# A change to a kernel

A Trainium2 kernel in raw Bass. Each change is traced through the code before it is run; then its result is given, and at the end why.

## The inputs

From the reference program:

~~~python
D_MODEL = 1024
BATCH = 1
SEQ = 512
DEPTH = 2
CHUNK = 64
EPS = 1e-6
PLE_DIM = 256
D_FF = 2816
FFN_RES = 0.5
N_EVEN = (DEPTH + 1) // 2
N_ODD = DEPTH // 2
GLA_HEADS = 4
GLA_V = D_MODEL // 2
GLA_DV = GLA_V // GLA_HEADS
GLA_QK = GLA_V // 2
GLA_DK = GLA_QK // GLA_HEADS
GLA_RANK = 16
GLA_GATE_TEMP = 16.0
LRU_WIDTH = D_MODEL // 2
LRU_BLOCKS = 8
LRU_BW = LRU_WIDTH // LRU_BLOCKS
CONV_W = 4
LRU_C = 8.0
MIX0_SPLITS = [int(c) for c in np.cumsum([GLA_QK, GLA_QK, GLA_V, GLA_V, GLA_RANK, LRU_WIDTH])]
MIX0_COLS = 2 * GLA_QK + 2 * GLA_V + GLA_RANK + 2 * LRU_WIDTH
MIX0_OUT = GLA_V + LRU_WIDTH
HG_DK = 128
HG_HEADS = D_MODEL // HG_DK
HG_DV = 128
HG_K = HG_HEADS * HG_DK
HG_V = HG_HEADS * HG_DV
MIX1_SPLITS = [HG_K, 2 * HG_K, 2 * HG_K + HG_V]
MIX1_COLS = 2 * HG_K + 2 * HG_V
MLA_HEADS = 8
QK_NOPE_DIM = 64
QK_ROPE_DIM = 32
V_HEAD_DIM = 64
Q_LORA_RANK = 256
KV_LORA_RANK = 128
QK_HEAD_DIM = QK_NOPE_DIM + QK_ROPE_DIM
D_ATTN = MLA_HEADS * V_HEAD_DIM
def setup_inputs(seed=0):
    out = dict(first_inputs(seed))
    for name, value in second_inputs(seed + 1).items():
        if name != "x":
            out[name + "_2"] = value
    return out
def setup_inputs(seed=0):
    import zlib
    import numpy as np
    out = dict(_drawn_inputs(seed))
    spreads = {}
    factors = {'ple_norm': 4.833,
     'gla_gate_bias': 3.187,
     'gla_head_norm': 2.734,
     'lru_conv_b': 2.976,
     'lru_ba': 8.0,
     'lru_bx': 8.0,
     'hgrn_lb_logits': 8.0,
     'hgrn_head_norm': 2.746,
     'norm2_w_2': 2.731,
     'b_ada_2': 3.376,
     'q_a_norm_w_2': 8.0,
     'kv_a_norm_w_2': 8.0,
     'q_nope_norm_w_2': 8.0,
     'q_pe_norm_w_2': 8.0,
     'k_nope_norm_w_2': 8.0,
     'k_pe_norm_w_2': 8.0,
     'conv_b_2': 8.0,
     'd_skip_2': 3.068,
     'ssd_norm_w_2': 4.032}
    for name, (base, spread) in spreads.items():
        noise = np.random.default_rng([zlib.crc32(name.encode()), seed]).standard_normal(out[name].shape)
        drawn = base * np.exp(spread * noise) if base else spread * noise
        out[name] = __import__('jax').numpy.asarray(drawn.astype(out[name].dtype))
    for name, factor in factors.items():
        out[name] = (out[name] * factor).astype(out[name].dtype)
    return out
~~~

## The kernel

This version passes the check below. Parts that the changes do not touch are left out, as marked.

~~~python
import numpy as np
from contextlib import ExitStack
import concourse.bass as bass
from concourse import mybir
F32 = mybir.dt.float32
F32R = mybir.dt.float32r
I32 = mybir.dt.int32
ALU = mybir.AluOpType
ACT = mybir.ActivationFunctionType
AX = mybir.AxisListType
MUL, ADD, SUB, MAX, MIN = ALU.mult, ALU.add, ALU.subtract, ALU.max, ALU.min
D, S, NF, FT, EPS = 1024, 512, 2816, 22, 1e-6
# ... lines 13 to 25 left out
        assert key in self.value, key
class Issued:
    def __init__(self, engine, inst):
        self.engine, self.inst = engine, inst
    def then_inc(self, sig, key, by=1):
        sig.count(key, by)
        self.engine.prev = (sig, key)
        if self.inst is not None:
            self.inst.then_inc(sig.sem, by)
class Engine:
    def __init__(self, e):
        self.e, self.seen, self.prev, self.side = e, {}, None, []
    def wait_ge(self, sig, key):
        if self.e is None:
            return
        v = sig.value[key]
        if self.seen.get(sig.sem.name, 0) < v:
            self.seen[sig.sem.name] = v
            self.e.wait_ge(sig.sem, v)
# ... lines 45 to 49 left out
    def dma(self, dst, src):
        return self.issue(lambda e: e.dma_start(dst, src))
# ... lines 52 to 62 left out
    def f(self, out, in_, func, **kw):
        return self.issue(lambda e: e.activation(out, in_, func, **kw))
class Vector(Engine):
# ... lines 66 to 71 left out
    def stt(self, out, a, s, b, op0, op1):
        return self.issue(lambda e: e.scalar_tensor_tensor(out=out, in0=a, scalar=s, in1=b, op0=op0, op1=op1))
    def copy(self, out, a):
        return self.issue(lambda e: e.tensor_copy(out, a))
# ... lines 76 to 88 left out
class Tensor(Engine):
    def mm(self, out, l, r, start=True, stop=True):
        return self.issue(lambda e: e.matmul(out, l, r, start=start, stop=stop, skip_group_check=True))
    def tr(self, out, in_, ident):
        return self.issue(lambda e: e.transpose(out, in_, ident))
# ... lines 94 to 104 left out
STAGES = [("ffn", 0, 0), ("mix0",), ("ffn", 0, 1), ("ple", 0), ("ffn", 1, 0), ("mix1",), ("ffn", 1, 1),
# ... lines 106 to 117 left out
def build(nc, I, out):
    with ExitStack() as ctx:
# ... lines 120 to 141 left out
        identr, _ = sb("ident", [128, 128], F32R)
        ident = identr[:, :].bitcast(F32)
# ... lines 144 to 148 left out
        R, _ = sb("R", [128, S])
# ... lines 150 to 184 left out
        vec_in, misc_in, stored = [signal(f"vec_in{i}") for i in range(3)], signal("misc_in"), signal("stored")
        used = signal("weights_used")
        formed = signal("pe_formed")
        hi_split, lo_split, ada_summed = signal("hi_split"), signal("lo_split"), signal("ada_summed")
        emptied = [Emptied(ctx.enter_context(nc.semaphore(f"emptied{i}"))) for i in range(8)]
        hi_part, squared, curved = signal("hi_part"), signal("squared"), signal("curved")
        lo_part, x_new, summed, worked = signal("lo_part"), signal("x_new"), signal("summed"), signal("worked")
# ... lines 192 to 203 left out
        def wide(key, name, W, c0, n, first=0, k0=0, kt=8):
# ... lines 205 to 335 left out
        for name, key in (("q_nope", 'q_nope_norm_w_2'), ("k_nope", 'k_nope_norm_w_2')):
            vec(name, 2, n=2, pieces=[((0, 2, 0, 64), I[key]), ((0, 2, 64, 128), I[key])])
        for name, key in (("dt_bias", 'dt_bias_2'), ("a_log", 'a_log_2'), ("d_skip", 'd_skip_2')):
            vec(name, 2, n=2, pieces=[((0, 2, 32, 40), I[key])])
        def vectors(queue, tile):
            for i, (t, dst, src) in enumerate(vec_moves):
                if t == tile:
                    last = i == 0 or all(m[0] != tile for m in vec_moves[i + 1:]) and tile != 1
                    queue.dma(dst, src).then_inc(vec_in[0 if i == 0 else 1 if tile == 0 else 2], "all" if last else ("part", i), 16)
# ... lines 345 to 356 left out
        od = out[0].rearrange("(b p) d -> p b d", p=128)
# ... lines 358 to 364 left out
            def take(self, key, hold=False, freed=None):
                while self.turn % 8 in self.held:
                    self.turn += 1
                b = self.turn % 8
                self.turn += 1
                bank_of[key] = b
                if b in self.kept:
                    self.pe.wait_ge(*self.kept[b])
                if freed is None:
                    emptied[b].expect(key)
                self.kept[b] = freed or (emptied[b], key)
                if hold:
                    self.held.add(b)
                return psum[b]
            def drop(self, key):
                self.held.discard(bank_of[key])
        def ps(key):
            return psum[bank_of.get(key, 0)]
        def left(key):
            return emptied[bank_of.get(key, 0)]
        def left_of(key):
            return (left(key), key)
        def pe_program(e):
# ... lines 388 to 390 left out
            def step(g):
                if g in ada_due:
# ... lines 393 to 396 left out
                    pe.tr(b[:, 128:256], adab[:, 128:256], ident[:, :]).then_inc(formed, ("ada", i))
# ... lines 398 to 406 left out
            def freed(s, name):
                if name[0] == "out":
                    return (x_new, (s, name[1]))
                if s[0] == "ffn2" and name[0] == "w3":
                    return (worked, (s, "gv", name[1]))
            def begin(s, names, ah, al, key, ks=range(8)):
                bs = []
                for k in ks:
                    a_h, a_l = tile(ah, k), tile(al, k)
                    for i, n in enumerate(names):
# ... lines 417 to 424 left out
                        done = pe.three(b[:, :], hi[:, k, :], lo[:, k, :], a_h, a_l, k == ks[0], k == ks[-1])
                        if k == ks[-1]:
# ... lines 427 to 443 left out
            def by_token(s, name, first, key, w=512):
                bs = [banks.take((s, name, "tok", first, t), True) for t in range(4)]
                for q in range(4):
# ... lines 447 to 449 left out
                    for t, b in enumerate(bs):
                        r = slice(128 * t, 128 * t + 128)
# ... lines 452 to 461 left out
            def means(key, src, last=None):
                b = banks.take(key)
                n = len(src) - 1
                for k in range(4):
                    for i, a in enumerate(src):
                        done = pe.mm(b[:, k:k + 1], a[:, 128 * k:128 * k + 128], last if i and last is not None else ones[:, 0:1], i == 0, i == n)
                done.then_inc(formed, key)
            def along(key, v, hold=False):
                b = banks.take(key, hold)
                for k in range(4):
                    done = pe.tr(b[:, 128 * k:128 * k + 128], v[:, k:k + 1].to_broadcast([128, 128]), ident[:, :])
                done.then_inc(formed, key)
            def token_means(s):
                if s[0] in DEFERRED:
                    b = banks.take(("tm", s))
                    pe.wait_ge(summed, (s, 7))
                    for k in range(4):
                        done = pe.tr(b[:, 128 * k:128 * k + 128], acc[:, 128 * k:128 * k + 128], ident[:, :])
# ... lines 480 to 484 left out
            def entered(s):
                bs = [banks.take((s, "T", "tok", 0, t), True) for t in range(4)]
                row = banks.take((s, "row"), True)
                for q in range(4):
# ... lines 489 to 491 left out
                    for t, b in enumerate(bs):
                        r = slice(128 * t, 128 * t + 128)
# ... lines 494 to 509 left out
            def opened(s, names):
# ... lines 511 to 516 left out
                for k in range(8):
# ... lines 518 to 530 left out
                    if k == 3:
                        b = banks.take((s, "c"))
                        pe.wait_ge(worked, (s, "shift"))
                        pe.tr(b[:, 0:128], adab[:, 0:128], ident[:, :])
                        pe.tr(b[:, 128:256], adab[:, 128:256], ident[:, :]).then_inc(formed, (s, "c"))
            def enter(s):
                if s is None or s[0] == "final":
                    return
                names = FIRST[s[0]]
                if s[0] in DEFERRED:
                    if s[0] == "ple":
                        praw = ar[:, 24:26, :].rearrange("p a n -> p (a n)").rearrange("p (b c) -> p b c", b=4)
                        pe.wait_ge(misc_in, (s, "in"))
                        for c in range(2):
                            b = banks.take((s, "pt", c), freed=(lo_part, (s, "p", c)))
                            for j in range(4):
                                done = pe.tr(b[:, 128 * j:128 * j + 128], praw[:, j, 128 * c:128 * c + 128], ident[:, :])
                            done.then_inc(formed, (s, "pt", c))
                    begin(s, names[:2], hh, hl, (s, "h"))
                    if s == STAGES[0]:
# ... lines 551 to 564 left out
                        if at == (0, 2):
                            token_means(s)
                        if at == (1, 1):
                            pe.wait_ge(pooled, ("rtok", s))
                            along(("al", s), rtok)
                else:
                    opened(s, names)
            def output():
                for t in range(8):
                    while t not in shown:
                        yield 1
# ... lines 576 to 584 stand in the diff
                for j in range(11):
                    for w in ("w1", "w3"):
                        for a in range(2):
                            product(s, (w, 2 * j + a), hh, hl, (s, "h"))
                if nxt is None:
                    chain = pe.beside(output())
                for m in range(4):
                    bs = [banks.take((s, "o", 2 * m + a), hold=True, freed=(x_new, (s, 2 * m + a))) for a in range(2)]
                    for k0, kt in ((0, 8), (8, 8), (16, 6)):
                        for a in range(2):
# ... lines 595 to 605 left out
                            if k0 == 16 and nxt is None:
                                shown.append(2 * m + a)
                enter(nxt)
                if nxt is None:
# ... lines 610 to 616 left out
            def ple(s, nxt):
# ... lines 618 to 620 left out
                def project(t):
# ... lines 622 to 624 left out
                    for k in range(2):
                        operand((s, "p"), k)
                        r = slice(128 * t, 128 * t + 128)
# ... lines 628 to 649 left out
            def mix0(s, nxt):
# ... lines 651 to 659 left out
                def decay():
# ... lines 661 to 667 left out
                    for t in range(2):
                        b = banks.take((s, "kt", t))
                        pe.wait_ge(worked, (s, "kd"))
                        for k in range(4):
                            done = pe.tr(b[:, 128 * k:128 * k + 128], A(18 + t)[:, 128 * k:128 * k + 128], ident[:, :])
# ... lines 673 to 688 left out
                def states(j):
# ... lines 690 to 692 left out
                    for i in range(2):
                        for h, b in enumerate(bs):
                            r = slice(64 * h, 64 * h + 64)
# ... lines 696 to 698 left out
                def frames(j):
# ... lines 700 to 702 left out
                    for i in range(2):
                        for d in range(4 * j, 4 * j + 4):
                            h0 = 64 * (d % 2)
                            c = 256 * (d // 2 % 2) + 128 * i
                            for q, b in enumerate(bs):
                                r = slice(64 * q, 64 * q + 64)
# ... lines 709 to 712 left out
                def turn(hd):
                    b = banks.take((s, "tt", hd))
                    pe.wait_ge(*left_of((s, "o", 1, 1)))
                    for k in range(4):
                        done = pe.tr(b[:, 128 * k:128 * k + 128], A(22 + k)[:, 128 * hd:128 * hd + 128], ident[:, :])
# ... lines 718 to 1087 left out
            def constants():
# ... lines 1089 to 1091 left out
                pe.tr(b[:, 0:128], V[:, 0, :], ident[:, :])
                pe.tr(b[:, 128:256], V[:, 1, :], ident[:, :])
                pe.tr(b[:, 256:384], V[:, 2, :], ident[:, :]).then_inc(formed, "vt12")
# ... lines 1095 to 1105 left out
            pe.wait_ge(curved, "ident")
            pe.wait_ge(pooled, "consts")
            for _ in range(4):
                pe.mm(bs[0][:, 0:128], ident[:, :], ones[:, :])
            for k in range(4):
                pe.wait_ge(x_in[k], "all")
                for t, b in enumerate(bs):
                    done = pe.tr(b[:, 128 * k:128 * k + 128], xs_in[:, k, 128 * t:128 * t + 128], ident[:, :])
# ... lines 1114 to 1118 left out
            pe.tr(b[:, 0:32], V[0:32, 0, :], ident[0:32, 0:32]).then_inc(formed, "vt0")
            b = banks.take("awake", freed=arrived(1))
            for _ in range(14):
                pe.mm(b[:, 0:128], ident[:, :], ones[:, :])
            con = constants()
            enter(STAGES[0])
            pe.beside(con)
            for i, s in enumerate(STAGES):
# ... lines 1127 to 1129 left out
        def act_program(e):
# ... lines 1131 to 1134 left out
            def step(g):
                while at[0] < len(mms) and at[0] <= g + 2:
# ... lines 1137 to 1142 left out
                    act.f(hi, src, ACT.Copy).then_inc(hi_split, i)
# ... lines 1144 to 1157 left out
            def square(s, t):
                act.wait_ge(*((x_new, (BEFORE[s], t)) if s in BEFORE else arrived(t)))
# ... lines 1160 to 1170 left out
            def norm_tile(s, t):
                name, i = {"ffn": lambda: ("ffn_norm", 16 * s[1] + 8 * s[2]), "mix0": lambda: ("mix_norm", 0),
                           "mix1": lambda: ("mix_norm", 8), "ple": lambda: ("ple_norm", 8 * s[1])}[s[0]]()
                act.wait_ge(*((x_new, (BEFORE[s], t)) if s in BEFORE else arrived(t)))
                if BEFORE.get(s, ("",))[0] == "ple":
                    act.wait_ge(used, G_of[(BEFORE[s], "gate", 7)])
                act.f(hh[:, t, :], x[:, t, :], ACT.Copy, scale=col(name, i + t)).then_inc(hi_part, (s, "h", t))
            def gained(nxt, t):
                s = normed_by(nxt)
                act.wait_ge(x_new, (BEFORE[nxt], t))
# ... lines 1181 to 1183 left out
                act.f(hh[:, t, :], x[:, t, :], ACT.Copy, scale=G[:, t:t + 1]).then_inc(hi_part, (s, "h0", t))
            def after(nxt, t):
                if nxt is None:
# ... lines 1187 to 1190 left out
                elif t < 7:
# ... lines 1192 to 1196 left out
            def squares(nxt, t):
                if nxt is None:
                    return
                square(nxt, t)
            def modulated(s, sh, t):
                bufs = [T1[0], T1[1], T3[0], T3[1]]
# ... lines 1203 to 1209 left out
                act.f(hh[:, t, :], bufs[t % 4][:, :], ACT.Identity, bias=mod[:, o + t:o + t + 1]).then_inc(hi_part, (s, "h", t))
# ... lines 1211 to 1218 left out
            def enter(s):
                if s is None or s[0] == "final":
                    return
                names = FIRST[s[0]]
                if s[0] in DEFERRED:
                    begin(s, names[:2])
                    if s == STAGES[0]:
# ... lines 1226 to 1229 left out
                    if s[0] == "ple":
# ... lines 1231 to 1234 left out
                        for c in range(4):
                            r = slice(512 * c, 512 * c + 512)
                            act.f(wh4[:, r], wraw[:, r], ACT.Copy).then_inc(hi_part, (s, "pw", c))
                        for c in range(2):
                            act.wait_ge(formed, (s, "pt", c))
                            act.f(ch[:, c, :], ps((s, "pt", c))[:, :], ACT.Copy).then_inc(hi_part, (s, "p", c))
# ... lines 1241 to 1243 left out
                    act.f(R[:, :], ps(("al", s))[:, :], ACT.Copy).then_inc(left(("al", s)), ("al", s))
# ... lines 1245 to 1248 left out
                begin(s, names)
                for t in range(8):
                    if t == 5:
                        step(G_of[(s, "w1", 1)])
                    modulated(s, 3, t)
                act.f(R[:, :], ps(("al", s))[:, :], ACT.Copy).then_inc(left(("al", s)), ("al", s))
            def output():
                bufs = [T1[0], T1[1], T3[0], T3[1], sq[0], sq[1], acc, R]
                for t in range(8):
                    while t not in shown:
# ... lines 1259 to 1265 stand in the diff
            def ffn(s, nxt):
                for j in range(11):
                    for a in range(2):
                        t = 2 * j + a
                        product(s, "w1", t)
                        if s[0] == "ffn":
                            act.wait_ge(*left_of((s, "w1", t)))
                            act.f(T1[a][:, :], T1[a][:, :], ACT.Silu).then_inc(curved, (s, "g", t))
                        elif j == 0:
                            act.wait_ge(*left_of((s, "w1", t)))
# ... lines 1276 to 1281 left out
                    for a in range(2):
# ... lines 1283 to 1285 left out
                        act.f(uh[:, t, :], T3[a][:, :], ACT.Copy).then_inc(hi_part, (s, "u", t))
                if nxt is None:
                    chain = act.beside(output())
                for m in range(4):
                    for k0 in (0, 8, 16):
                        for a in range(2):
                            step(G_of[(s, "w2", k0, 2 * m + a)])
                            act.advance()
                            if k0 == 16:
                                after(nxt, 2 * m + a)
                                if nxt is None:
                                    shown.append(2 * m + a)
                enter(nxt)
                if nxt is None:
# ... lines 1300 to 1326 left out
            def final(s, nxt):
                entered(nxt)
                act.wait_ge(formed, ("al", s))
                act.f(R[:, :], ps(("al", s))[:, :], ACT.Copy).then_inc(left(("al", s)), ("al", s))
            def part(key, src, dst):
                act.f(dst, src, ACT.Copy).then_inc(hi_part, key)
            def mix0(s, nxt):
                Gc = sm[:, 0:16].rearrange("p (j c) -> p j c", j=2)
                kdt = A(8, 2).rearrange("p a n -> p (a n)").rearrange("p (b n) -> p b n", b=4)
                bufs = [T1[0], T1[1], T3[0], T3[1]]
                for n in (("lr", 0), ("k", 0), ("k", 1)):
                    product(s, *n)
                def decay():
# ... lines 1340 to 1359 left out
                    for t in range(2):
                        act.wait_ge(formed, (s, "kt", t))
                        act.f(kdt[:, :, 128 * t:128 * t + 128], ps((s, "kt", t))[:, :].rearrange("p (b n) -> p b n", b=4),
                              ACT.Copy).then_inc(left((s, "kt", t)), (s, "kt", t))
# ... lines 1364 to 1366 left out
                def lru():
# ... lines 1368 to 1374 left out
                    def decays(t0):
# ... lines 1376 to 1380 left out
                        for t in (t0, t0 + 1):
                            act.wait_ge(curved, (s, "a", t))
                            act.f(A(30 + t), A(30 + t), ACT.Tanh, scale=clam[:, t:t + 1]).then_inc(curved, (s, "th", t))
                            act.f(bufs[t][:, :], A(ga[t]), ACT.Square).then_inc(curved, (s, "a2", t))
# ... lines 1385 to 1527 left out
            def mix2(s, nxt):
# ... lines 1529 to 1535 left out
                def convolved(t):
# ... lines 1537 to 1540 left out
                    act.f(T3[t % 2][:, :], ps((s, "xb", t))[:, :], ACT.Copy).then_inc(left((s, "xb", t)), (s, "xb", t))
                act.wait_ge(formed, (s, "row"))
                act.f(A(12)[:, 0:424], ps((s, "row"))[:, 0:424], ACT.Copy).then_inc(left((s, "row")), (s, "row"))
# ... lines 1544 to 1546 left out
                for c in (2, 0, 1):
                    act.wait_ge(formed, (s, "tt", c))
                    scale = col("q_a", 2 * l + c) if c < 2 else col("kv_a", l)
                    act.f(ch[:, c, :], ps((s, "tt", c))[:, :], ACT.Copy, scale=scale).then_inc(hi_part, (s, "a", c))
# ... lines 1551 to 1560 left out
                for k in range(4):
# ... lines 1562 to 1566 left out
                    act.f(vt[:, k, :], ps((s, "v", k))[:, :], ACT.Copy, scale=rv[:, k:k + 1]).then_inc(left((s, "v", k)), (s, "v", k))
# ... lines 1568 to 1580 left out
                def gate(t):
# ... lines 1582 to 1584 left out
                    act.f(A(24 + t), ps((s, "z", t))[:, :], ACT.Copy).then_inc(left((s, "z", t)), (s, "z", t))
                step(G_of[(s, "qu", 0)])
                for k in range(4):
# ... lines 1588 to 1591 left out
                    act.f(Qt[:, k, 0:384], ps((s, "qu", 0, k))[:, 0:384], ACT.Copy).then_inc(left((s, "qu", 0, k)), (s, "qu", 0, k))
# ... lines 1593 to 1602 left out
                act.f(T1[1][64:96, :], ps((s, "kpe"))[64:96, :], ACT.Copy).then_inc(curved, (s, "kpe"))
                act.f(A(11)[64:96, :], ps((s, "kpe"))[64:96, :], ACT.Copy).then_inc(left((s, "kpe")), (s, "kpe"))
# ... lines 1605 to 1610 left out
                def heads_turned(hd):
# ... lines 1612 to 1615 left out
                    act.f(T1[1][0:64, :], ps(key)[0:64, :], ACT.Copy, scale=kq[0:64, :]).then_inc(curved, key)
                    act.f(A(11)[0:64, :], ps(key)[64:128, :], ACT.Copy, scale=kq[64:128, :]).then_inc(left(key), key)
# ... lines 1618 to 1631 left out
                def turn(hd):
                    for k in (0, 1, 2):
# ... lines 1634 to 1637 left out
                        act.f(PT(hd, k), ps(key)[:, 0:256 if k == 2 else 512], ACT.Copy).then_inc(left(key), key)
                def values(j):
                    key = (s, "val", j)
                    act.wait_ge(formed, key)
                    act.f(Kt[:, :, 128 * j:128 * j + 128], ps(key)[:, :].rearrange(tok4, b=4), ACT.Copy).then_inc(left(key), key)
                def mixed(k):
                    if k < 3:
                        act.wait_ge(formed, (s, "qt", 7))
                        act.f(mixed_h[k].rearrange(tok4, b=4), Kt[:, :, 128 * k:128 * k + 128], ACT.Copy).then_inc(hi_part, (s, "c", k))
# ... lines 1647 to 1653 left out
                def states():
# ... lines 1655 to 1662 left out
                    def turned(t):
                        act.wait_ge(formed, (s, "xt", t))
                        act.f(Bt[t - 4], ps((s, "xt", t))[:, :], ACT.Copy).then_inc(left((s, "xt", t)), (s, "xt", t))
# ... lines 1666 to 1689 left out
                    act.f(hl[:, 6, :], A(43), ACT.Copy).then_inc(hi_part, (s, "ad"))
# ... lines 1691 to 1748 left out
            def constants():
# ... lines 1750 to 1773 left out
                act.f(turns[:, 0, :, :], angle, ACT.Sin, scale=0.5).then_inc(curved, "half")
# ... lines 1775 to 1777 left out
            act.wait_ge(pooled, "ident")
            act.f(identr[:, :], ident0, ACT.Copy).then_inc(curved, "ident")
# ... lines 1780 to 1782 left out
            act.f(above[:, :], above0, ACT.Copy).then_inc(curved, "above")
            def copied(t):
                act.wait_ge(formed, ("xin", t))
                act.f(x[:, t, :], ps(("xin", t))[:, :], ACT.Copy).then_inc(curved, ("xin", t))
            def split(g, half):
                hi, _, src, key = slices(g, half)
                act.wait_ge(*((raw_in[0], 0) if half else (first_in, "all")))
                act.f(hi, src, ACT.Copy).then_inc(hi_split, key)
# ... lines 1791 to 1816 left out
        def dve_program(e):
# ... lines 1818 to 1820 left out
            def shifted(g, some=None):
# ... lines 1822 to 1826 left out
                for t in rows:
                    k = first + t
                    shift = mod[:, 48 * s[1] + o + k:48 * s[1] + o + k + 1]
                    if k == 0:
# ... lines 1831 to 1833 left out
                        elif s[1]:
                            dve.wait_ge(formed, (("ffn2", 0), "c"))
                        dve.ts(adab[:, 0:w], src[:, t, 0:w], shift, MUL).then_inc(worked, (s, "shift", 0))
                    else:
                        dve.own()
                        dve.stt(adab[:, 0:w], src[:, t, 0:w], shift, adab[:, 0:w], MUL,
                                ADD).then_inc(worked, (s, "shift", k) if k < 7 else (s, "shift"))
            def step(g):
# ... lines 1842 to 1848 left out
                while at[0] < len(order):
# ... lines 1850 to 1857 left out
                    else:
# ... lines 1859 to 1865 left out
                        for t in range(1, 8):
                            dve.own()
                            dve.stt(adab[:, 0:256], src[:, t, :], c_act[:, t:t + 1], adab[:, 0:256], MUL,
# ... lines 1869 to 1883 left out
            def add_square(s, t):
# ... lines 1885 to 1887 left out
                if s[0] == "final":
# ... lines 1889 to 1891 left out
                    dve.stt(T1[0][:, :], sq[t % 2][:, :], f2[:, t:t + 1], T1[0][:, :], MUL, ADD).then_inc(summed, (s, "f2", t))
                dve.own()
                if t == 1:
                    e = EPS / 128 if s[0] in DEFERRED else EPS * D / 128
                    dve.stt(acc[:, :], acc[:, :], e, sq[1][:, :], ADD, ADD).then_inc(summed, (s, 1))
# ... lines 1897 to 1899 left out
            def norm_tile(s, t):
# ... lines 1901 to 1903 left out
                dve.stt(hl[:, t, :], x[:, t, :], col(name, i + t), hh[:, t, :].bitcast(F32), MUL, SUB).then_inc(lo_part, (s, "h", t))
            def gained(nxt, t):
                s = normed_by(nxt)
                dve.wait_ge(hi_part, (s, "h0", t))
                dve.stt(hl[:, t, :], x[:, t, :], G[:, t:t + 1], hh[:, t, :].bitcast(F32), MUL, SUB).then_inc(lo_part, (s, "h0", t))
            def after(nxt, t):
                if nxt is None:
# ... lines 1911 to 1916 left out
            def gains(s, name, sc):
                l = s[1]
                dve.wait_ge(worked, ("mod", 47))
                return dve.stt(G[:, :], mod[:, 48 * l + 8 * sc:48 * l + 8 * sc + 8], 1.0, cols(name, 8 * l, 8), ADD, MUL)
            def modulated(s, sh, r, key=None):
                bufs = [T1[0], T1[1], T3[0], T3[1]]
                at_sh = 48 * s[1] + 8 * sh
                def low(t):
                    dve.wait_ge(hi_part, (s, "h", t))
                    dve.stt(hl[:, t, :], bufs[t % 4][:, :], mod[:, at_sh + t:at_sh + t + 1], hh[:, t, :].bitcast(F32), ADD,
                            SUB).then_inc(lo_part, (s, "h", t))
                for t in range(8):
                    if t > 3:
                        dve.wait_ge(lo_part, (s, "h", t - 4))
                    o = dve.stt(bufs[t % 4][:, :], x[:, t, :], G[:, t:t + 1], r, MUL, MUL)
# ... lines 1932 to 1949 left out
            def token_roots(s):
# ... lines 1951 to 1953 left out
                else:
                    dve.copy(tk, ps(("tm", s))[:, 0:4]).then_inc(left(("tm", s)), ("tm", s))
            def enter(s):
                if s is None or s[0] == "final":
                    return
                names = FIRST[s[0]]
                if s[0] in DEFERRED:
                    begin(s, names[:2])
                    if s[0] == "ple":
# ... lines 1963 to 1965 left out
                        for c in range(4):
                            r = slice(512 * c, 512 * c + 512)
# ... lines 1968 to 1972 left out
                    if s == STAGES[0]:
# ... lines 1974 to 1978 left out
                    if s == STAGES[0]:
# ... lines 1980 to 1987 left out
                dve.wait_ge(formed, (s, "c"))
                dve.rsum(t8[4][:, 0:2], ps((s, "c"))[:, 0:256].rearrange("p (a n) -> p a n", a=2)).then_inc(left((s, "c")), (s, "c"))
                dve.wait_ge(formed, ("al", s))
                for t in modulated(s, 3, ps(("al", s))[:, :]):
                    pass
                step(G_of[(s, "w1", 1)])
            def output():
                bufs = [T1[0], T1[1], T3[0], T3[1], sq[0], sq[1], acc, R]
                for t in range(8):
                    while t not in shown:
# ... lines 1998 to 2006 stand in the diff
                    dve.wait_ge(squared, (s, t))
            def ffn(s, nxt):
                for j in range(11):
                    for a in range(2):
                        t = 2 * j + a
                        product(s, "w1", t)
                        if s[0] == "ffn" or j == 0:
                            dve.wait_ge(used, G_of[(s, "w1", t)])
                            dve.wait_ge(*left_of(("al", s)))
                            dve.tt(T1[a][:, :], ps((s, "w1", t))[:, :], R[:, :], MUL).then_inc(left((s, "w1", t)), (s, "w1", t))
# ... lines 2017 to 2031 left out
                if nxt is None:
                    chain = dve.beside(output())
                elif nxt[0] == "mix2":
                    gains(nxt, "norm1", 1).then_inc(worked, (nxt, "G"))
                for m in range(4):
                    for k0 in (0, 8, 16):
                        for a in range(2):
                            g = G_of[(s, "w2", k0, 2 * m + a)]
                            step(g)
                            dve.advance()
                            if m == 3 and nxt and nxt[0] == "mix2":
                                for q in {(8, 1): (0,), (16, 0): (1, 2), (16, 1): (3,)}.get((k0, a), ()):
                                    shifted(G_of[(nxt, "T", q)])
                            if k0 == 16:
                                t = 2 * m + a
# ... lines 2047 to 2053 stand in the diff
                enter(nxt)
                if nxt is None:
                    dve.finish(chain)
            def out_product(s, nxt, gate=None, rest=False):
                if nxt[0] == "ffn2":
                    gains(nxt, "norm2", 4).then_inc(worked, (nxt, "G"))
                if not rest:
                    begin(s, [("out", 0), ("out", 1)])
                for t in range(8):
                    product(s, "out", t)
# ... lines 2064 to 2066 left out
                    if gate:
                        dve.stt(x[:, t, :], b[:, :], gate(t), x[:, t, :], MUL, ADD).then_inc(x_new, (s, t))
                    else:
                        dve.tt(x[:, t, :], b[:, :], x[:, t, :], ADD).then_inc(x_new, (s, t))
# ... lines 2071 to 2074 left out
            def ple(s, nxt):
                def add(t):
# ... lines 2077 to 2081 left out
                    dve.tt(x[:, t, :], x[:, t, :], A(16 + t), ADD).then_inc(x_new, (s, t))
                if nxt[0] == "final":
# ... lines 2084 to 2087 left out
                    dve.stt(f2, cols("final_norm", 0, 8), 1.0, cols("final_norm", 0, 8), MUL, MUL).then_inc(worked, (nxt, "f2", 0))
# ... lines 2089 to 2111 left out
                if nxt[0] == "final":
                    step(G_of[(to, "T", 0)])
                    dve.wait_ge(formed, ("tm2", nxt))
                    dve.copy(r2, ps(("tm2", nxt))[:, 0:4]).then_inc(left(("tm2", nxt)), ("tm2", nxt))
# ... lines 2116 to 2122 left out
            def rescaled(t):
                s = ("final",)
                dve.wait_ge(*left_of(("al", s)))
                dve.stt(x[:, t, :], x[:, t, :], col("final_norm", t), R[:, :], MUL, MUL).then_inc(x_new, (s, t))
            def conv(key, dst, src, w, b):
                dve.own()
                dve.ts(dst, src, w(3), MUL, s2=b, op1=ADD).then_inc(worked, (*key, 0))
                for k in range(1, 4):
                    dve.own()
                    dve.stt(dst[:, k:S], src[:, 0:S - k], w(3 - k), dst[:, k:S], MUL,
# ... lines 2133 to 2136 left out
            def shares(dst, n, p=32):
                return dve.copy(dst[p:p + 32, 0:8 * n].rearrange("p (c n) -> p c n", n=n),
                                ident[p:p + 32, p:p + 8].unsqueeze(2).to_broadcast([32, 8, n]))
# ... lines 2140 to 2150 left out
            def mix0(s, nxt):
# ... lines 2152 to 2195 left out
                bufs = [T1[0], T1[1], T3[0], T3[1]]
                def lru():
                    gi, ga = [10, 11, 15, 14], [12, 13, 16, 17]
                    def inputs(t0):
# ... lines 2200 to 2203 left out
                        for t in (t0, t0 + 1):
                            dve.wait_ge(curved, (s, "a2", t))
                            dve.wait_ge(curved, (s, "th", t))
                            dve.stt(A(30 + t), bufs[t][:, :], 1.0, A(30 + t), ADD, MUL).then_inc(worked, (s, "om", t))
# ... lines 2208 to 2229 left out
                for j in range(2):
# ... lines 2231 to 2233 left out
                    dve.stt(A(20 + j), ps(k)[:, :], 0.125, R[:, :], MUL, MUL).then_inc(left(k), k)
                by_token(s, "v", 0)
                by_rows(s, "v", 0, vt)
                def states(j):
                    for c in (2 * j, 2 * j + 1):
# ... lines 2239 to 2241 left out
                        if c == 0:
                            dve.copy(sts[:, 0, :], ps(k)[:, :]).then_inc(left(k), k)
# ... lines 2244 to 2266 left out
                def turn(hd):
# ... lines 2268 to 2270 left out
                    dve.stt(A(26 + hd), ps(k)[:, :], col("gla_head_norm"), A(26 + hd), MUL, MUL).then_inc(left(k), k)
# ... lines 2272 to 2314 left out
            def mix1(s, nxt):
# ... lines 2316 to 2319 left out
                def decay(g):
# ... lines 2321 to 2325 left out
                    dve.stt(z4, z4, 0.0, w4, MIN, SUB).then_inc(worked, (s, "L", g))
# ... lines 2327 to 2348 left out
                    for t in ts:
                        dve.wait_ge(curved, (s, "dec", g))
                        dve.stt(A(24 + t), A(24 + t), onelb[:, t:t + 1], A(8 + t), MUL, MUL).then_inc(worked, (s, "kd", t))
# ... lines 2352 to 2360 left out
                for t in range(8):
# ... lines 2362 to 2367 left out
                    for i in TURNED[t]:
                        k = (s, "kt", i)
                        dve.wait_ge(formed, k)
                        dve.copy(kdt[:, :, 128 * i:128 * i + 128], ps(k)[:, :].rearrange("p (b n) -> p b n", b=4)).then_inc(left(k), k)
                stt_buf = [[A(40), A(41)], [A(42), T3[0][:, :]]]
                def states(j):
                    for c in (2 * j, 2 * j + 1):
                        new, old = stt_buf[c % 2], stt_buf[(c + 1) % 2]
                        for q in range(2):
                            k = (s, "st", c, q)
                            dve.wait_ge(formed, k)
                            if c == 0:
                                dve.copy(new[q], ps(k)[:, :]).then_inc(left(k), k)
# ... lines 2381 to 2403 left out
                def turn(*heads):
                    for hd in heads:
# ... lines 2406 to 2408 left out
                        dve.stt(A(16 + hd), ps(k)[:, :], col("hgrn_head_norm"), A(8 + hd), MUL, MUL).then_inc(left(k), k)
# ... lines 2410 to 2436 left out
            def mix2(s, nxt):
# ... lines 2438 to 2454 left out
                dve.stt(kq, col("q_nope", l), -SC, col("k_nope", l), MUL, MUL).then_inc(worked, (s, "kq"))
# ... lines 2456 to 2458 left out
                for t in range(4):
                    k = (s, "T", "tok", 0, t)
                    dve.wait_ge(used, G_of[(s, "T", 3)])
                    dve.stt(Tt[:, t, 0:424], ps(k)[:, 0:424], root[:, t:t + 1], A(12)[:, 0:424], MUL, ADD).then_inc(left(k), k)
# ... lines 2463 to 2469 left out
                for c in (2, 0, 1):
                    scale = col("q_a", 2 * l + c) if c < 2 else col("kv_a", l)
                    dve.wait_ge(hi_part, (s, "a", c))
                    dve.stt(cl[:, c, :], ps((s, "tt", c))[:, :], scale, ch[:, c, :].bitcast(F32), MUL, SUB).then_inc(lo_part, (s, "a", c))
# ... lines 2474 to 2487 left out
                for k in range(4):
                    dve.wait_ge(formed, (s, "kn", k))
                    dve.copy(Kt[:, k, :], ps((s, "kn", k))[:, :]).then_inc(left((s, "kn", k)), (s, "kn", k))
# ... lines 2491 to 2540 left out
                for k in range(4):
# ... lines 2542 to 2545 left out
                    dve.copy(Qt[:, k, 384:768], ps((s, "qu", 1, k))[:, 0:384]).then_inc(left((s, "qu", 1, k)), (s, "qu", 1, k))
# ... lines 2547 to 2557 left out
                def heads_turned(hd):
# ... lines 2559 to 2562 left out
                    dve.copy(Q[0:96, :], ps((s, "qt", hd))[0:96, :]).then_inc(left((s, "qt", hd)), (s, "qt", hd))
# ... lines 2564 to 2588 left out
                def states():
# ... lines 2590 to 2612 left out
                    def state(c):
                        k = (s, "sn", c)
                        if c == 0:
                            dve.wait_ge(formed, k)
                            dve.copy(PV[1], ps(k)[:, :]).then_inc(left(k), k)
# ... lines 2618 to 2630 left out
                    def frames(t):
# ... lines 2632 to 2634 left out
                        dve.tt(E[:, 128:S], E[:, 128:S], ps((s, "y2", t))[:, 128:S], MUL).then_inc(left((s, "y2", t)), (s, "y2", t))
                        dve.wait_ge(formed, (s, "y", t))
                        dve.stt(y, y, dskip[:, 4 * l + t:4 * l + t + 1], ps((s, "y", t))[:, :], MUL, ADD).then_inc(left((s, "y", t)), (s, "y", t))
                        dve.own()
                        dve.wait_ge(*left_of((s, "y2", t)))
                        dve.tt(y[:, 128:S], y[:, 128:S], E[:, 128:S], ADD).then_inc(worked, (s, "y0", t))
# ... lines 2641 to 2648 left out
                    dve.copy(T1[0][:, 0:64], ps((s, "dtk"))[:, 0:64]).then_inc(left((s, "dtk")), (s, "dtk"))
                    dve.wait_ge(formed, (s, "ends"))
                    dve.copy(al, ps((s, "ends"))[:, 0:32].rearrange("p (h b) -> p b h", b=4)).then_inc(left((s, "ends")), (s, "ends"))
# ... lines 2652 to 2660 left out
                    for g in range(2):
                        k = (s, "gm", g)
                        dve.wait_ge(formed, k)
                        dve.copy(Gm[g], ps(k)[:, :]).then_inc(left(k), k)
# ... lines 2665 to 2701 left out
                    dve.stt(sm[:, 4:8], sm[:, 8:12], EPS, sm[:, 12:16], ADD, ADD).then_inc(worked, (s, "v8"))
# ... lines 2703 to 2712 left out
                def between():
# ... lines 2714 to 2723 left out
                    if i == 4:
# ... lines 2725 to 2728 left out
                        dve.tt(cm[:, 0:32].rearrange("p (h b) -> p h b", b=4),
                               ad.rearrange(tok4, b=4)[:, :, 127].unsqueeze(1).to_broadcast([128, 8, 4]),
                               ident[:, 32:40].unsqueeze(2).to_broadcast([128, 8, 4]), MUL).then_inc(worked, (s, "ends"))
# ... lines 2732 to 2763 left out
            def constants():
                dve.wait_ge(formed, "vt12")
                dve.copy(VT[:, 32:384], ps("vt12")[:, 32:384]).then_inc(left("vt12"), "vt12")
# ... lines 2767 to 2769 left out
                dve.stt(t8[3][:, 0:4], cols("lru_lambda", 0, 4), 0.0, t8[2][:, 0:4], MIN, SUB).then_inc(worked, "lam3")
# ... lines 2771 to 2800 left out
                dve.copy(dskip, ps("skip")[:, 0:8]).then_inc(left("skip"), "skip")
# ... lines 2802 to 2808 left out
                dve.copy(pos, A(41)[:, 4:8].bitcast(I32)).then_inc(worked, "a0")
# ... lines 2810 to 2816 left out
                for i, cc in enumerate((c1, c2, c3)):
                    dve.own()
                    dve.stt(angle, nt, -cc, angle, MUL, ADD).then_inc(worked, ("a4", i))
# ... lines 2820 to 2825 left out
            def copied(t):
                dve.wait_ge(formed, ("xin", t))
                dve.copy(x[:, t, :], ps(("xin", t))[:, :]).then_inc(x_new, (None, t))
# ... lines 2829 to 2836 left out
            dve.copy(VT[:, 0:32], ps("vt0")[:, 0:32]).then_inc(left("vt0"), "vt0")
# ... lines 2838 to 2844 left out
            norm_tile(STAGES[0], 3)
            split(0, 1)
            split(1, 1)
            for t in range(4, 8):
                norm_tile(STAGES[0], t)
            step(0)
            for t in range(8):
                add_square(STAGES[0], t)
            con = constants()
            enter(STAGES[0])
            dve.beside(con)
            for i, s in enumerate(STAGES):
# ... lines 2857 to 2859 left out
        def pool_program(e):
            pool = Vector(e)
            n = [0]
            def then(inst, key=None):
                n[0] += 1
                inst.then_inc(pooled, ("op", n[0]) if key is None else key)
# ... lines 2866 to 2873 left out
            then(pool.select(ident0, [[-1, 128]], 0, 1, ALU.not_equal, 1.0), "ident")
# ... lines 2875 to 2883 left out
            def roots(s):
                if s is not None:
                    pool.wait_ge(*left_of(("tm", s)))
                    power(rtok, tk, 4, ("rtok", s))
            def inputs(s):
# ... lines 2889 to 2892 left out
                pool.dma(praw, I['p'][l, 0].rearrange("(b p) c -> p b c", p=128)).then_inc(misc_in, (s, "p"), 16)
                pool.dma(wraw.rearrange("p (t n) -> p t n", t=2),
# ... lines 2895 to 2902 left out
            def mix0(s, nxt):
# ... lines 2904 to 2906 left out
                for a, name in enumerate(('lru_wa', 'lru_wx')):
                    for h in range(2):
                        pool.dma(wbd[64 * h:64 * h + 64, a, :, 64 * h:64 * h + 64],
                                 I[name][0].rearrange("(t h) i j -> h i t j", h=2)[h]).then_inc(misc_in, (s, "wbd", a, h), 16)
                pool.dma(ar[0:16, 12, 0:256], I['gla_gate_up'][0]).then_inc(misc_in, (s, "in"), 16)
# ... lines 2912 to 2925 left out
            def mix2(s, nxt):
# ... lines 2927 to 2935 left out
                for i in range(2):
                    for j in range(2):
                        w = signed[:, 64 * i + 32 * j:64 * i + 32 * j + 32].unsqueeze(1).to_broadcast([128, 4, 32])
                        t4 = tables[i][j].rearrange(tok4, b=4)
                        for h in range(2):
                            c = slice(16 * h, 16 * h + 16)
# ... lines 2942 to 2975 left out
            roots(STAGES[0])
# ... lines 2977 to 2979 left out
            for w, src in rows:
                pool.dma(rowv[:, at:at + w], src.to_broadcast([128, w])).then_inc(misc_in, ("row", at), 16)
                at += w
            for b in range(4):
                pool.dma(ar[:, 41, 4 + b:5 + b].bitcast(I32),
                         I['positions_2'][0, 128 * b:128 * b + 128].rearrange("(p o) -> p o", o=1)).then_inc(misc_in, "rows" if b == 3 else ("pos", b), 16)
            pool.wait_ge(misc_in, "rows")
            for s in STAGES:
                {"ffn": ffn, "ffn2": ffn, "mix0": mix0, "mix1": mix1, "mix2": mix2, "ple": ple, "final": final}[s[0]](s, NEXT[s])
        def sp_program(e):
            sp_q = Engine(e)
            def send(n):
# ... lines 2992 to 3001 left out
                if n >= RAW:
                    sp_q.wait_ge(*tail[n - RAW])
                if n == 0:
                    (d, r), = moves
                    sp_q.dma(d[:, 0:4], r[:, 0:4]).then_inc(first_in, "all", 16)
                    moves = [(d[:, 4:8], r[:, 4:8])]
                for i, (d, r) in enumerate(moves):
                    sp_q.dma(d, r).then_inc(raw_in[n % RAW], n if i == len(moves) - 1 else (n, i), 16)
            for b in range(4):
                sp_q.dma(xs_in[:, b, :], xin[:, b, :]).then_inc(x_in[b], "all", 16)
            for n in range(len(chunks)):
# ... lines 3013 to 3020 stand in the diff
                      hi_part, squared, curved, lo_part, x_new, summed, worked, pooled]
        for program in (pe_program, act_program, dve_program, pool_program, sp_program):
            program(None)
        for sig in everything:
            sig.n = 0
        block = ctx.enter_context(nc.Block())
        block.tensor(lambda e: pe_program(e))
        block.scalar(lambda e: act_program(e))
        block.vector(lambda e: dve_program(e))
        block.gpsimd(lambda e: pool_program(e))
        block.sync(lambda e: sp_program(e))
def kernel(**inputs):
# ... lines 3033 to 3042 left out
    out = nc.dram_tensor("out_0", (1, S, D), F32, kind="ExternalOutput").ap()
# ... lines 3044 to 3046 left out
~~~

## The check

Each version is built for the chip and then run in the instruction-level simulator with its race detector on. The run must end, and the outputs must be finite and agree with the reference within bounds. A version can fail by a data race, a semaphore race, a deadlock, NaN or inf, wrong values, a read of memory that it has not written, or a refusal by the build. The simulator fills memory that was never written with NaN and refuses most reads of bytes that still belong to an earlier tile. The race detector takes semaphore waits and drains, with what follows from them, as order. Queue order serves between TensorE's matmuls and transposes, except in the row-tile case below; on another engine it does not order a compute instruction's write after an earlier compute instruction's read, whatever the distance. It also counts as data races, when nothing orders them, two engines on one PSUM bank and 32-partition quadrant, reads included; two matmuls from different row tiles of one tiling mode into one bank and quadrant; and two Pool instructions in which different Q7 cores both read or both write the same 16 partitions, the cores being counted from each operand's start partition. A wait on an engine's compute instruction covers its earlier compute instructions. Most reads of SBUF or PSUM bytes last written under another tensor's name are refused, padding included.

## Change 1, to the kernel above

~~~diff
--- before.py
+++ after.py
@@ -576,9 +576,11 @@
                     if t < 6:
                         yield 1
                     b = banks.take(("res", t))
-                    pe.wait_ge(x_new, (STAGES[-1], t))
                     for k in range(4):
+                        pe.wait_ge(x_new, (STAGES[-1], t) if t < 7 or k > 1 else (STAGES[-1], "half"))
                         done = pe.tr(b[:, 128 * k:128 * k + 128], x[:, t, 128 * k:128 * k + 128], ident[:, :])
+                        if t == 7 and k == 1:
+                            done.then_inc(formed, ("res", "half"))
                     done.then_inc(formed, ("res", t))
             shown = []
             def ffn(s, nxt):
@@ -1259,7 +1261,10 @@
                         yield 1
                     if t < 6:
                         yield 1
-                    if t % 2:
+                    if t == 7:
+                        act.wait_ge(formed, ("res", "half"))
+                        act.f(bufs[t][:, 0:256], ps(("res", t))[:, 0:256], ACT.Copy).then_inc(curved, ("res", "half"))
+                    elif t % 2:
                         act.wait_ge(formed, ("res", t))
                         act.f(bufs[t][:, :], ps(("res", t))[:, :], ACT.Copy).then_inc(left(("res", t)), ("res", t))
             shown = []
@@ -1998,9 +2003,10 @@
                         yield 1
                     if t < 6:
                         yield 1
-                    if t % 2 == 0:
+                    if t % 2 == 0 or t == 7:
+                        c = slice(256 if t == 7 else 0, S)
                         dve.wait_ge(formed, ("res", t))
-                        dve.copy(bufs[t][:, :], ps(("res", t))[:, :]).then_inc(left(("res", t)), ("res", t))
+                        dve.copy(bufs[t][:, c], ps(("res", t))[:, c]).then_inc(left(("res", t)), ("res", t))
             shown = []
             def x_free(s, t):
                 if s != ("mix2", 0):
@@ -2047,7 +2053,9 @@
                                 dve.wait_ge(used, g)
                                 x_free(s, t)
                                 f = 0.5 if s[0] == "ffn" else mod[:, 48 * s[1] + 40 + t:48 * s[1] + 41 + t]
-                                dve.stt(x[:, t, :], ps((s, "o", t))[:, :], f, x[:, t, :], MUL, ADD).then_inc(x_new, (s, t))
+                                for c in (slice(0, 256), slice(256, S)) if nxt is None and t == 7 else (slice(0, S),):
+                                    o = dve.stt(x[:, t, c], ps((s, "o", t))[:, c], f, x[:, t, c], MUL, ADD)
+                                    o.then_inc(x_new, (s, t if c.stop == S else "half"))
                                 after(nxt, t)
                                 if nxt is None:
                                     shown.append(t)
@@ -3013,8 +3021,13 @@
                 send(n)
             bufs = [T1[0], T1[1], T3[0], T3[1], sq[0], sq[1], acc, R]
             for t in range(8):
+                o, a = od[:, :, 128 * t:128 * t + 128], bufs[t][:, :].rearrange("p (b n) -> p b n", b=4)
+                if t == 7:
+                    sp_q.wait_ge(curved, ("res", "half"))
+                    sp_q.dma(o[:, 0:2], a[:, 0:2]).then_inc(stored, "half", 16)
+                    o, a = o[:, 2:4], a[:, 2:4]
                 sp_q.wait_ge(*left_of(("res", t)))
-                sp_q.dma(od[:, :, 128 * t:128 * t + 128], bufs[t][:, :].rearrange("p (b n) -> p b n", b=4)).then_inc(stored, t, 16)
+                sp_q.dma(o, a).then_inc(stored, t, 16)
             sp_q.wait_ge(stored, 7)
             sp_q.wait_ge(misc_in, (("ple", 1), "in"))
         everything = [*raw_in, *vec_in, *x_in, first_in, misc_in, stored, used, formed, hi_split, lo_split, ada_summed, *emptied,
~~~

### Trace

1. Diff in order.
   - PE `output()`: for t = 7 the wait on `x_new` splits by k. k = 0, 1 use key `(STAGES[-1], "half")`, and k = 2, 3 use `(STAGES[-1], 7)`. A new increment of `formed`, key `("res","half")`, follows k = 1. The bank is that of `("res", 7)`.
   - ACT `output()`: t = 7 copies bank columns 0:256 into R 0:256 and increments `curved` instead of `left`.
   - DVE `output()`: t = 7 is added. It copies bank columns 256:512 into R 256:512 and increments `left(("res",7))`.
   - DVE `ffn`: the last x update, t = 7, becomes two `stt` of 256 columns. They increment `x_new` with `(s,"half")` and `(s,7)`.
   - SP: t = 7 becomes two DMAs. The first waits on `curved`, the second on `left_of(("res",7))`. The `stored` keys are "half" and 7.

2. The split update on DVE. For t = 7 the loop runs c = 0:256, then c = 256:512, each computing `x[:, t, c] = ps((s,"o",t))[:, c]*f + x[:, t, c]`. The columns are disjoint, so the second reads nothing the first wrote and needs no `own()`. Both inputs and the output span 128 partitions. f is a [128,1] column of `mod` or 0.5, as before. `(s,"half")` counts n+1 and `(s,7)` counts n+2 on `x_new`. Is the bank of `("o",7)` let go too early? It was taken with `freed=(x_new, (s, 2 * m + a))`, which for 7 is the key of the second half, so a later taker waits for both reads. That closes.

3. PE reading x early. k = 0 waits for "half" and reads `x[:, 7, 0:128]`, and k = 1 reads 128:256. Both ranges lie in the first `stt`. k = 2 and 3 wait for `(s,7)` and read 256:512. While k = 0, 1 read, the second `stt` writes x columns 256:512 only, so the SBUF bytes are disjoint. Is the output bank of the transposes the one DVE still reads, `("o",7)`? `take` waits on what `self.kept[b]` names for that bank, here `x_new` at the second half's key, if the two coincide. If they differ, the banks are separate. Either way this is ordered.

4. Cycle check. DVE's first half needs no result of the residual transposes. PE k = 0, 1 need the first half, and k = 2, 3 need the second. ACT needs `formed` "half". DVE's copy needs `formed` 7. SP needs both. No wait points backwards, and the keys are counted in the dry pass `program(None)` before use. No deadlock shows.

5. Bank of `("res",7)`, PE against ACT. The writes are `pe.tr(b[:, 128*k : 128*k+128], ...)` for k = 0..3. These are four 512-byte column ranges of one 2 KiB bank, on all 128 partitions and so all four quadrants. With the change:
   - PE: tr k=0, tr k=1 (+1 `formed`, "half"), wait `x_new` (s,7), tr k=2, tr k=3 (+1 `formed`, 7).
   - ACT: wait `formed` "half", read bank columns 0:256, +1 `curved`.

   What orders ACT's read against tr k=2? PE's only wait between k=1 and k=2 is `x_new` at `(s,7)`, which DVE increments after its second `stt`. That `stt` does not wait for ACT's copy: in the DVE loop the two halves follow each other with no wait between. ACT does not wait for `formed` 7 either, only for the half. So ACT's read of columns 0:256 and PE's writes of columns 256:512 are concurrent in the wait graph.

   Are disjoint columns enough? The Trainium skill's PSUM page says the hazard is the bank and the 32-partition quadrant, not the address: a TensorE write and a ScalarE read in the same bank and quadrant at the same time collide even at disjoint columns. The check counts two engines on one bank and quadrant as a race. Before the change ACT waited for `("res", 7)`, after all four transposes, so this overlap did not exist. This is a failure.

6. Same bank, ACT against DVE. DVE waits `formed` `("res",7)`, then reads columns 256:512. ACT reads columns 0:256 after `formed` "half". DVE waits on nothing ACT increments here: `curved` `("res","half")` is waited for by SP only. PE's increment for 7 does not carry ACT's copy, since PE never waits for it. So ACT's read and DVE's read of one bank are also unordered, and the check includes reads against reads. A second, independent conflict.

7. Could timing save it? The detector takes waits and drains as order, so a gap in time does not help. Both pairs lack an edge on every schedule.

8. The R buffer. ACT writes R 0:256 after `formed` "half", which rests on DVE's first half-`stt`. That increment covers earlier DVE work, including the printed read of R by `dve.tt(T1[a]..., R, MUL)` in the last `ffn`. DVE writes R 256:512 after `formed` 7. ACT's earlier write of R was followed by DVE's `dve.wait_ge(*left_of(("al", s)))`, so the overwrite comes later. ACT and DVE halves are disjoint SBUF bytes. Nothing wrong in the printed lines.

9. `emptied` accounting. `take(("res",7))` without `freed` expects one increment of that key. ACT no longer gives it and DVE gives it once. The count is balanced. It does not cover ACT's read, but no later taker of that bank is printed after t = 7.

10. SP. The first DMA reads `a[:, 0:2]`, R columns 0:256, after ACT's `curved`. The second reads `a[:, 2:4]`, columns 256:512, after DVE's `left`. Shapes on both sides are [128, 2, 128]. The final `sp_q.wait_ge(stored, 7)` asks for the whole running total, 9 × 16 = 144, so every store has landed. Data is right and the output complete.

11. Weighing. Values, counts, shapes and termination come out sound. The fault is the bank of `("res",7)`: ACT reads it while PE may still write it (step 5), then ACT and DVE read it unordered (step 6). The PE/ACT pair is met first. The column split is by address, whereas the hazard is by bank and quadrant, and no wait restores the order. The forecast is a data race in the form of a PSUM bank conflict.

Verdict before the run: it fails with a data race (chance of passing: 4 in 100).

### Result

The version failed with a data race.

~~~text
PsumBankConflict: PSUM bank conflict (core 0): Activation READ(ps5) and the earlier PE WRITE(ps5) both use PSUM bank 5, partitions 0-31, and nothing orders them: the earlier instruction is PE instruction #14280 and engine Activation is only synchronized with PE instructions through #14278.
Prior Instruction I-17104 :  PE Matmult out=[dt.float32@ps5_set+384:[[512, 128], [1, 128]]] in=[dt.float32@ident_68_set:[[128, 128], [1, 128]], dt.float32@x_49_set+3968:[[4096, 128], [1, 128]]] start_tensor_calc=True stop_tensor_calc=True is_transpose=True tile_size=(128, 128) tile_position=(0, 0)  update:S[pe_formed]++1
Current Instruction I-20281 : ACT Activation wait:S[pe_formed]>=439 out=[dt.float32@R_74_set:[[512, 128], [1, 256]]] in=[dt.float32@ps5_set:[[512, 128], [1, 256]], 0, 1, 0] func=ActivationFunctionType.Copy  update:S[curved]++1
~~~

## Trying a fix

Step 5 found it: ACT's wait `pe_formed >= 439` covers PE through #14278, the k = 1 transpose, while #14280 writes `ps5` at +384, k = 3. Step 6 gives the second pair. The two halves need different banks; another wait would undo the overlap.

~~~diff
--- before.py
+++ after.py
@@ -576,6 +576,8 @@
                     if t < 6:
                         yield 1
-                    b = banks.take(("res", t))
+                    b = banks.take(("res", t)) if t < 7 else banks.take(("res", "half"), freed=(curved, ("res", "half")))
                     for k in range(4):
+                        if t == 7 and k == 2:
+                            b = banks.take(("res", t))
                         pe.wait_ge(x_new, (STAGES[-1], t) if t < 7 or k > 1 else (STAGES[-1], "half"))
                         done = pe.tr(b[:, 128 * k:128 * k + 128], x[:, t, 128 * k:128 * k + 128], ident[:, :])
@@ -1264,5 +1266,5 @@
                     if t == 7:
                         act.wait_ge(formed, ("res", "half"))
-                        act.f(bufs[t][:, 0:256], ps(("res", t))[:, 0:256], ACT.Copy).then_inc(curved, ("res", "half"))
+                        act.f(bufs[t][:, 0:256], ps(("res", "half"))[:, 0:256], ACT.Copy).then_inc(curved, ("res", "half"))
                     elif t % 2:
                         act.wait_ge(formed, ("res", t))
~~~

ACT alone reads the first bank, and PE writes k = 2, 3 into another bank that only DVE reads, so both pairs vanish. The `freed` key makes any later taker wait for ACT, and `emptied` still gets its one increment for `("res", 7)`. The extra `take` waits for the earlier user of its bank, whose release precedes ACT's or DVE's last copy, so no cycle shows. Left-out lines around the bank holds leave a small risk. Chance of passing: 90 in 100.

The patched version passed the check.

The run confirms that the patched version passes, with both bank pairs gone; it was not run on a chip. The patch cures the fault: the halves take different banks, and the early copy and store stay, at the price of one more bank. The cause's "The two halves need different banks" is too strong: a PE wait for ACT's copy before k = 2 would order both pairs too and keep the early start. The forecast's release order of the extra bank guesses at left-out lines.

## Why change 1 failed

The rule: two engines touching one PSUM bank and 32-partition quadrant must be ordered, reads included, whatever the columns. The check states it, and the Trainium skill's PSUM page says the same. Before the change, ACT alone read this bank, and its `act.wait_ge(formed, ("res", t))` waited for a count raised after all four transposes.

The chip is exposed too: by the skill page, overlap at disjoint columns raises `PSUM_COLLISION`, and reads mostly return wrong data. Whether the two overlap in time on silicon was not run.

The trace in hindsight. The forecast was right, by the right cause, and step 5 decided it. The message names k = 3 rather than k = 2; both are unordered.

Step 6's second conflict, ACT against DVE reads, follows from the printed waits, but no run reported it. The patched version does not have it, because DVE's `("res", 7)` now has its own bank. Step 9's remark on later takers rests on printed lines only. The pass of the patched version, which keeps the split `stt` and both DMAs, supports steps 2 and 10.

To carry over. When a consumer on another engine is released after part of a PSUM tile is written, check whether the producer's remaining writes or any access by a third engine share that bank and quadrant, since disjoint columns give no protection. Separate banks or quadrants for the parts, or waits that order every such pair, must be visible in the code.
